# A change to a kernel

A Trainium2 kernel in Tile. Each change is traced through the code before it is run; then its result is given, and at the end why.

## The inputs

From the reference program:

~~~python
D_MODEL = 1024
BATCH = 1
SEQ = 512
DEPTH = 2
EPS = 1e-6
DA_HEADS = 8
DA_QK_DIM = 64
DA_V_DIM = 2 * DA_QK_DIM
DA_WIDTH = DA_HEADS * DA_V_DIM
Q_BLOCK = 128
ML_HEADS = 4
ML_QK_DIM = 128
ML_V_DIM = 256
ML_WIDTH = ML_HEADS * ML_V_DIM
ML_CHUNK = 128
CONV_WIDTH = 4
SG_GROUPS = 8
SG_CHUNK = 128
SG_WIDTH = 2 * D_MODEL
SG_GROUP_DIM = SG_WIDTH // SG_GROUPS
EVEN_SIZES = (
    DA_HEADS * 2 * DA_QK_DIM,
    DA_HEADS * 2 * DA_QK_DIM,
    DA_WIDTH,
    DA_WIDTH,
    2 * ML_HEADS * ML_QK_DIM,
    ML_WIDTH,
    ML_HEADS,
    ML_HEADS,
    ML_WIDTH,
    ML_WIDTH,
)
EVEN_IN = sum(EVEN_SIZES)
ODD_SIZES = (SG_WIDTH, SG_WIDTH, SG_WIDTH)
ODD_IN = sum(ODD_SIZES)
DEPTH_2 = 1
N_META = 16
CONV_WIDTH_2 = 3
D_CONV = D_MODEL
CONV_GROUPS = 16
SB_HEAD_DIM = 64
SB_HEADS = 16
D_ATTN = SB_HEADS * SB_HEAD_DIM
N_BRANCH = 2
D_IN = 3 * D_CONV + 3 * D_ATTN + N_BRANCH * D_MODEL
D_FF = 2816
RMS_EPS = 1e-6
_drawn_inputs = setup_inputs
def setup_inputs(seed=0):
    out = dict(first_inputs(seed))
    for name, value in second_inputs(seed + 1).items():
        if name != "x":
            out[name + "_2"] = value
    return out
def setup_inputs(seed=0):
    import zlib
    import numpy as np
    out = dict(_drawn_inputs(seed))
    spreads = {}
    factors = {'l0_b_igate': 64.0,
     'l0_conv_b': 3.16,
     'l0_lambda_q2': 5.565,
     'l0_lambda_k2': 27.493,
     'b_gate_2': 8.0,
     'l0_lambda_q1': 64.0,
     'l0_lambda_k1': 64.0}
    for name, (base, spread) in spreads.items():
        noise = np.random.default_rng([zlib.crc32(name.encode()), seed]).standard_normal(out[name].shape)
        drawn = base * np.exp(spread * noise) if base else spread * noise
        out[name] = __import__('jax').numpy.asarray(drawn.astype(out[name].dtype))
    for name, factor in factors.items():
        out[name] = (out[name] * factor).astype(out[name].dtype)
    return out
~~~

## The kernel

This version passes the check below. Parts that the changes do not touch are left out, as marked.

~~~python
import itertools
from contextlib import ExitStack
import concourse.bass as bass
import concourse.tile as tile
from concourse import mybir
from concourse._compat import with_exitstack
F32 = mybir.dt.float32
F32R = mybir.dt.float32r
BF16 = mybir.dt.bfloat16
AF = mybir.ActivationFunctionType
ALU = mybir.AluOpType
AX = mybir.AxisListType
PSUM = bass.MemoryType.PSUM
EPS = 1e-6
MARK = lambda n: None
NEG = -1.0e30
SET_LN_EXP = 6
SET_GELU = 11
SET_SIGMOID = 2
D = 1024
S = 512
KT = 8
META = 16
L2 = 528
Q0 = 12
NQ = 516
HQ = 258
FF = 2816
@with_exitstack
def kernel_body(ctx: ExitStack, tc: tile.TileContext, a, out):
    nc = tc.nc
    V, A, G, T = nc.vector, nc.scalar, nc.gpsimd, nc.tensor
    pp = ctx.enter_context(tc.tile_pool(name="pp", bufs=1, space=PSUM))
    dr = ctx.enter_context(tc.tile_pool(name="dr", bufs=1, space=bass.MemoryType.DRAM))
    const = ctx.enter_context(tc.tile_pool(name="const", bufs=1))
    xsp = ctx.enter_context(tc.tile_pool(name="xsp", bufs=18))
    wrp = ctx.enter_context(tc.tile_pool(name="wrp", bufs=3))
    wsp = ctx.enter_context(tc.tile_pool(name="wsp", bufs=3))
    nrm = ctx.enter_context(tc.tile_pool(name="nrm", bufs=1))
    last = {}
    def load_set(set_id, *after):
        ins = A.add_instruction(mybir.InstLoadActFuncSet(
            name=nc.get_next_instruction_name(), act_func_set_id=set_id,
            engine=mybir.EngineType.Activation, ins=[], outs=[]))
        for i in after:
            behind(ins, last[i])
        last["load"] = ins
    def behind(ins, other):
        tc.add_manual_dep(ins.ins, other.ins.name,
                          mybir.DependencyInfo(mybir.DependencyClass.NoSync, mybir.DependencyReason.DATA),
                          reason="functions")
    rings = {}
    def banks(**kinds):
        rings.clear()
        rings.update((kind, itertools.cycle(ids)) for kind, ids in kinds.items())
    def pst(kind, n=512, name="ps"):
        return pp.tile([128, n], F32, tag=f"b{next(rings[kind])}", name=name)
    banks(mm=(0, 1, 2), at=(3, 4, 5, 6, 7))
    def split(src, hi, lo):
        A.copy(hi, src)
        V.tensor_tensor(lo, src, hi.bitcast(F32), op=ALU.subtract)
    def split_scaled(src, sc, hi, lo):
        A.activation(hi, src, AF.Copy, scale=sc)
        V.scalar_tensor_tensor(lo, src, sc, hi.bitcast(F32), op0=ALU.mult, op1=ALU.subtract)
    def load_w(w, k0, nk, c0, ncol):
        raw = wrp.tile([128, nk, ncol], F32, tag="wraw", name="wraw")
        nc.sync.dma_start(raw, w[k0 * 128:(k0 + nk) * 128, c0:c0 + ncol].rearrange("(k p) c -> p k c", p=128))
        return raw
    def split_w(raw, pool=None, tag=""):
        pool = pool or wsp
        sh = list(raw.shape)
        hi = pool.tile(sh, F32R, tag="whi" + tag, name="whi")
        lo = pool.tile(sh, F32R, tag="wlo" + tag, name="wlo")
        split(raw, hi, lo)
        return hi, lo
    def mm3(ps, ah, al, bh, bl, first, last, **kw):
        T.matmul(ps, lhsT=ah, rhs=bh, start=first, stop=False, **kw)
        T.matmul(ps, lhsT=ah, rhs=bl, start=False, stop=False, **kw)
        T.matmul(ps, lhsT=al, rhs=bh, start=False, stop=last, **kw)
    def w_cols(w, c0, n):
        for c in range(c0, c0 + n, 128):
            yield split_w(load_w(w, 0, KT, c, 128))
    def proj(wt, xs, c0, n):
        ps = pst("mm", n)
        wh, wl = wt
        for k in range(KT):
            mm3(ps, wh[:, k, :], wl[:, k, :], xs[k][0][:, c0:c0 + n], xs[k][1][:, c0:c0 + n], k == 0, k == KT - 1)
        return ps
    def ctile(shape, dt=F32, name="c"):
        return const.tile(shape, dt, tag=name, name=name)
    MARK('init')
    load_set(SET_LN_EXP)
    ones = ctile([128, 128], name="ones")
    G.memset(ones, 1.0)
    ident = ctile([128, 128], name="ident")
    G.affine_select(ident, ones, pattern=[[1, 128]], compare_op=ALU.is_equal, fill=0.0, base=0, channel_multiplier=-1)
    identb = ctile([128, 128], BF16, name="identb")
    A.copy(identb, ident)
    epsc = ctile([128, 1], name="epsc")
    G.memset(epsc, EPS)
    def mask(name, n, base, cm, step, op, fill):
        m = ctile([128, 2, n], BF16, name=name)
        f = new_acc()[:, :n]
        G.memset(f, 0.0)
        G.affine_select(f, f, pattern=[[step, n]], compare_op=op, fill=fill, base=base, channel_multiplier=cm)
        for i in range(2):
            A.copy(m[:, i], f)
        return m
    vecs = [
# ... lines 110 to 114 left out
    CUTS = (0, 42, 115, 213)
# ... lines 116 to 121 left out
    def load_params(rows, c0, n, eng):
        for nm, m in vecs:
            if c0 <= col0[nm] < c0 + n:
                src = a[nm]
                if len(src.shape) == 3:
                    src = src.rearrange("o k c -> (o k) c")
                src = src.rearrange("k (r c) -> (k r) c" if len(src.shape) == 2 else "(r c) -> r c", c=128)
                r = col0[nm] - c0
                eng.dma_start(rows[r:r + m, :], src)
    def put_params(rows, c0, n):
        ps = pst("at", 128, "ps_p")
        T.transpose(ps[:, :n], rows[:n, :], ident[:n, :n])
        V.tensor_copy(pcol[:, c0:c0 + n], ps[:, :n])
    def pv(name, i):
        c = col0[name] + i
        return pcol[:, c:c + 1]
    hd = dr.tile([KT, 128, L2], F32, name="hd")
    h = [None] * KT
    def new_h(pool):
        for i in range(KT):
            h[i] = pool.tile([128, L2], F32, tag=f"h{i}", name=f"h{i}")
    def load_h(pool, c0, n):
        new_h(pool)
        for i in range(KT):
            nc.sync.dma_start(h[i][:, c0:c0 + n], hd[i][:, c0:c0 + n])
    def save_h(i, c0, n):
        nc.sync.dma_start(hd[i][:, c0:c0 + n], h[i][:, c0:c0 + n])
    def new_xs():
        return (xsp.tile([128, L2], F32R, tag="xs", name="xh"), xsp.tile([128, L2], F32R, tag="xs", name="xl"))
    def square_into(acc, src, c, first, add):
        if first:
            A.activation(acc[:, c], src, AF.Square)
        else:
            tag = "sq" if add is V else "sp"
            sq = nrm.tile([128, 272], F32, tag=tag, name="sq", bufs=2)[:, :c.stop - c.start]
            A.activation(sq, src, AF.Square)
            add.tensor_tensor(acc[:, c], acc[:, c], sq, op=ALU.add)
    def make_xs(i, x_, gname, c0, c, acc):
        hs = h[i][:, c0 + c.start:c0 + c.stop]
        split_scaled(hs, pv(gname, i), x_[0][:, c], x_[1][:, c])
        square_into(acc, hs, c, i == 0, G)
    def rsqrt_rows(ps, dst, width):
        A.activation(dst, ps, AF.Ln, scale=1.0 / width, bias=epsc[:ps.shape[0], 0:1])
        return A.activation(dst, dst, AF.Exp, scale=-0.5)
    def new_acc():
        return nrm.tile([128, L2], F32, tag="acc", name="acc", bufs=2)
    def stats_bc(acc, r, width, cuts, kind="at"):
        for c in cuts:
            ps = pst(kind, c.stop - c.start, "ps_st")
            T.matmul(ps, lhsT=ones, rhs=acc[:, c], start=True, stop=True)
            last["bc"] = rsqrt_rows(ps, r[:, c], width)
    def stats_tok(acc, r, width, ts):
        ps = pst("at", 4, "ps_rt")
        for t in ts:
            T.matmul(ps[:, t:t + 1], lhsT=acc[:, t * 128:(t + 1) * 128], rhs=ones[:, 0:1], start=True, stop=True)
        c = slice(ts[0], ts[-1] + 1)
        last["tok"] = rsqrt_rows(ps[:, c], r[:, c], width)
    def new_rb():
        return nrm.tile([128, L2], F32, tag="rbc", name="rbc", bufs=2)
    def new_rt():
        return nrm.tile([128, 4], F32, tag="rtok", name="rtok")
    def sigmoid_exp(d, pool, tag, bufs, n):
        s = pool.tile([128, n], F32, tag=tag, name="sg", bufs=bufs)
        V.tensor_scalar(s, d, -80.0, None, op0=ALU.max)
        A.activation(s, s, AF.Exp, scale=-1.0)
        A.activation(s, s, AF.Ln, bias=1.0)
        A.activation(s, s, AF.Exp, scale=-1.0)
        return s
    def evac_y(ps, yt, acc, i, c, gname):
        A.activation(yt[:, c], ps, AF.Copy, scale=pv(gname, i))
        for o in range(c.start, c.stop, 272):
            e = min(o + 272, c.stop)
            square_into(acc, ps[:, o - c.start:e - c.start], slice(o, e), i == 0, V)
    def post_norm(yo, acc, r, c, hc0, then):
        stats_bc(acc, r, D, [c], "pn")
        for i in range(KT):
            (G if i % 4 == 3 else V).tensor_tensor(yo[i][:, c], yo[i][:, c], r[:, c], op=ALU.mult)
            hs = h[i][:, hc0 + c.start:hc0 + c.stop]
            V.tensor_tensor(hs, hs, yo[i][:, c], op=ALU.add)
            then(i)
    HALVES = (slice(0, 256), slice(256, 512))
    kw = dict(skip_group_check=True)
    def out_proj(w, y, new_y, hp, yo, acc, gname, groups, order, done, ahead=False):
        HOLD = 8
# ... lines 206 to 209 left out
        def mms(gi, j, m, wh, wl, yh, yl, c):
            mc = slice(m * 128, (m + 1) * 128)
            mm3(state[gi][0][m][:, c], wh[:, mc], wl[:, mc], yh[:, c], yl[:, c], j == 0, j == 15,
                skip_group_check=gi == end)
        def step(gi, j):
            m0, ids = groups[gi]
            n = len(ids)
            if j == 0:
                state[gi] = [[pp.tile([128, S], F32, tag=f"b{b}", name="ps_o") for b in ids], None]
# ... lines 219 to 225 left out
            if keep:
                yh, yl = hp.tile([128, S], F32R, tag=f"yh{j}", name="yh"), new_y(F32R)
# ... lines 228 to 257 left out
    wif = nrm.tile([128, 272], F32, tag="sp", name="wif", bufs=2)[:, :KT * 8].rearrange("p (k c) -> p k c", k=KT)
    sp = tc.alloc_tile_pool(name="start", bufs=1)
    rb, rt = new_rb(), new_rt()
    prow = [sp.tile([128, 128], F32, tag=f"prow{i}", name=f"prow{i}") for i in range(2)]
    xt = [sp.tile([128, D], F32, tag=f"xt{t}", name=f"xt{t}") for t in range(4)]
# ... lines 263 to 273 left out
    ps = pst("at", 128, "ps_p")
    T.transpose(ps[:, :KT], prow[1][:KT, :], ident[:KT, :KT])
    V.tensor_copy(pg, ps[:, :KT])
    xs = [new_xs() for _ in range(KT)]
    ss = sp.tile([128, 4], F32, tag="ss", name="ss")
    hdt = hd.rearrange("k p c -> p k c")
    for t in range(4):
        c = slice(t * 128, (t + 1) * 128)
        sqx = sp.tile([128, D], F32, tag="sqx", name="sqx")
        A.activation(sqx, xt[t], AF.Square, accum_out=ss[:, t:t + 1])
        rsqrt_rows(ss[:, t:t + 1], rt[:, t:t + 1], D)
        hs = sp.tile([128, KT, 128], F32, tag="hs", name="hs", bufs=2)
        for j in range(2):
# ... lines 287 to 292 left out
            V.tensor_copy(hs[:, 4 * j:4 * j + 4, :], ps.rearrange("p (a b) -> p a b", a=4))
        nc.sync.dma_start(hdt[:, :, META + t * 128:META + (t + 1) * 128], hs)
    ps = pst("at", S, "ps_rb")
    for t in range(4):
        dg = sp.tile([128, 128], F32, tag="dg", name="dg", bufs=2)
        G.tensor_scalar(dg, ident, rt[:, t:t + 1], None, op0=ALU.mult)
        T.matmul(ps[:, t * 128:(t + 1) * 128], lhsT=ones, rhs=dg, start=True, stop=True)
    rb = rb[:, :S]
    A.copy(rb, ps)
    put_params(prow[0], 0, CUTS[1])
    sp.release()
    def tok_proj(w, c0, xs, raw=None):
        halves = [split_w(raw[k // 4] if raw else load_w(w, k, 4, c0, 256)) for k in (0, 4)]
        for t in range(4):
            ps = pst("mm", 256, "ps_v")
            for k in range(KT):
                wh, wl = halves[k // 4]
                c = slice(t * 128, (t + 1) * 128)
                mm3(ps, xs[k][0][:, c], xs[k][1][:, c], wh[:, k % 4, :], wl[:, k % 4, :], k == 0, k == KT - 1)
            yield t, ps
    w = a["l0_w_in"]
    with ExitStack() as l0:
        yp = l0.enter_context(tc.tile_pool(name="y0", bufs=16, reuse_waits="tile"))
        y = {}
        def new_y(dt=F32):
            return yp.tile([128, S], dt, tag="y", name="y")
        lp = tc.alloc_tile_pool(name="ml", bufs=1, reuse_waits="tile")
        rp = tc.alloc_tile_pool(name="mlr", bufs=1, side="right", reuse_waits="tile")
        late = {"so", "zs", "zg", "nt", "rd", "cols"}
        def lt(tag, bufs=1, n=S, dt=F32, p=128, name=None):
            return (rp if tag in late else lp).tile([p, n] if isinstance(n, int) else [p] + list(n), dt, tag=tag, name=name or tag, bufs=bufs)
        def v_proj(c0):
            vh = lt("vh", 2, (4, 256), F32R)
            vl = lt("vl", 2, (4, 256), F32R)
            for t, ps in tok_proj(w, c0, xs):
                split_scaled(ps, rt[:, t:t + 1], vh[:, t, :], vl[:, t, :])
            return vh, vl
        def silu_gate(ps):
            z = lt("t", 2)
            V.tensor_tensor(z, ps, rb, op=ALU.mult)
            sg = sigmoid_exp(z, lp, "sg", 3, S)
            G.tensor_tensor(sg, sg, z, op=ALU.mult)
            return sg
# ... lines 336 to 340 left out
        G.affine_select(selc, selc, pattern=[[1, 4], [0, 128]], compare_op=ALU.is_equal, fill=0.0, base=0,
                        channel_multiplier=-1)
        A.copy(sel, selc)
        m_st = lt("m_st", n=(4, 128), dt=BF16)
        mf = lt("dm", 1, (4, 128))
        G.memset(mf, 0.0)
        G.affine_select(mf, mf, pattern=[[0, 4], [1, 128]], compare_op=ALU.is_ge, fill=-NEG, base=0,
                        channel_multiplier=-1)
        A.copy(m_st, mf)
        wifh, wifl = (new_acc().bitcast(F32R)[:, :KT * 36].rearrange("p (k c) -> p k c", k=KT) for _ in range(2))
        for x_ in (wifh, wifl):
# ... lines 352 to 355 left out
        ps = pst("st", S, "ps_g")
# ... lines 357 to 367 left out
        A.activation(lf, lf, AF.Exp, scale=-1.0)
        A.activation(lf, lf, AF.Ln, bias=1.0)
# ... lines 370 to 389 left out
        A.activation(em, em, AF.Exp, scale=-1.0)
        ps = pst("at", 64, "ps_ac").rearrange("p (i a b) -> p i a b", i=4, a=4)
        for i, src in enumerate((ig, em, iw)):
            for c in range(4):
                T.transpose(ps[:, i, c, :], src[:, c * 128:(c + 1) * 128], ident[:4, :4])
        ends = iw.rearrange("p (c l) -> p c l", c=4)[:, :, 127]
        for hd_ in range(4):
            T.matmul(ps[:, 3, hd_, :], lhsT=selc[:, hd_, :], rhs=ends, start=True, stop=True)
        cols = lt("cols", n=(4, 4, 4))
        V.tensor_copy(cols, ps)
# ... lines 400 to 402 left out
        VW = 258
        vbuf = [[lt(f"v{i}{p}", n=(4, VW), dt=F32R) for p in "hl"] for i in range(2)]
        for vh, vl in vbuf:
            for x_ in (vh, vl):
                G.memset(x_[:, :, 256:].bitcast(F32), 0.0)
            A.copy(vh[:, :, 256:257], ones[:, :4].rearrange("p (a b) -> p a b", a=4))
        def qk_proj(c0, ti, nm):
            ps = proj(next(w_cols(w, c0, 128)), xs, 0, S)
# ... lines 411 to 422 left out
        def others():
            for c0, c1 in zip(CUTS[1:], CUTS[2:]):
                rows = new_acc()[:, :128]
                load_params(rows, c0, c1 - c0, nc.sync)
                put_params(rows, c0, c1 - c0)
            V.tensor_scalar(da_g, pv("l0_da_head_g", 0), 1.0 - (0.8 - 0.6), None, op0=ALU.mult)
            hm = new_rb()[:, :KT * META].rearrange("p (a b) -> p a b", a=KT)
            for j in range(2):
                mt = new_acc()[:META, :512]
                nc.sync.dma_start(mt, a["meta_tokens_2"][:, j * 512:(j + 1) * 512])
                ps = pst("at", 4 * META, "ps_m").rearrange("p (a b) -> p a b", a=4)
                for i in range(4):
                    T.transpose(ps[:, i, :], mt[:, i * 128:(i + 1) * 128], ident[:META, :META])
                V.tensor_copy(hm[:, 4 * j:4 * j + 4, :], ps)
            nc.sync.dma_start(hdt[:, :, :META], hm)
            la = new_acc()[0:1, :]
            for i, nm in enumerate(("l0_lambda_q1", "l0_lambda_q2", "l0_lambda_k1", "l0_lambda_k2")):
# ... lines 440 to 446 left out
            ps = pst("at", 4, "ps_lam")
            T.matmul(ps[:, 0:1], lhsT=ones[0:1, :], rhs=lamr[:, 3:4], start=True, stop=True)
            V.tensor_copy(nlam, ps[:, 0:1])
        def sig_(e):
            A.activation(e, e, AF.Exp, scale=-1.0)
            A.activation(e, e, AF.Ln, bias=1.0)
            A.activation(e, e, AF.Exp, scale=-1.0)
        for hd_ in range(4):
            vh, vl = vbuf[hd_ % 2]
            for t, ps in tok_proj(w, 5120 + 256 * hd_, xs, None if hd_ else wv0):
                split_scaled(ps, rt[:, t:t + 1], vh[:, t, :256], vl[:, t, :256])
            qh, ql, _ = qk_proj(4096 + 128 * hd_, hd_, "q")
            kh, kl, kf = qk_proj(4608 + 128 * hd_, 4 + hd_, "k")
            ps = pst("st", S, "ps_bc")
            for i, src in enumerate((mrh, mrl)):
                T.matmul(ps, lhsT=sel[:, hd_, :], rhs=src, start=i == 0, stop=False)
            T.matmul(ps, lhsT=identb, rhs=m_st.rearrange("p a b -> p (a b)"), start=False, stop=True)
            dm = lt("dm", 1)
            for c in range(4):
# ... lines 466 to 468 left out
            for c in range(4):
                cs = slice(c * 128, (c + 1) * 128)
                mm3(ps[:, cs], kh[:, cs], kl[:, cs], qh[:, cs], ql[:, cs], True, True)
            st_ = lt("st", 1)
            V.scalar_tensor_tensor(st_, ps, 128.0 ** -0.5, dm, op0=ALU.mult, op1=ALU.mult)
# ... lines 474 to 483 left out
            for c in range(4):
                cs = slice(c * 128, (c + 1) * 128)
                pi = pst("nd", VW, "ps_i")
                mm3(pi, sth[:, cs], stl[:, cs], vh[:, c, :], vl[:, c, :], True, True)
                A.copy(nt[:, c, :], pi)
                if c > 0:
                    px = pst("nd", VW, "ps_x")
                    mm3(px, qh[:, cs], ql[:, cs], ch, cl, True, True)
                    V.scalar_tensor_tensor(nt[:, c, :], px, icol[:, c, hd_:hd_ + 1], nt[:, c, :], op0=ALU.mult, op1=ALU.add)
                if c < 3:
                    pc = pst("cs", VW, "ps_c")
                    mm3(pc, kwh[:, c, :], kwl[:, c, :], vh[:, c, :], vl[:, c, :], True, True)
                    cf = lt("cf", 2, VW)
                    if c == 0:
# ... lines 498 to 535 left out
        lp = tc.alloc_tile_pool(name="da", bufs=1, reuse_waits="tile")
        rp.release()
        rp = tc.alloc_tile_pool(name="dar", bufs=1, side="right", reuse_waits="tile")
        late = {"ah", "sq", "sh"}
        banks(mm=(0, 1), sc=(2, 3, 4), pt=(5, 6), po=(7,))
        onesr = lt("onesr", 1, 128, F32R)
        A.copy(onesr, ones)
        streams = {nm: w_cols(w, base, D) for nm, base in (("q", 0), ("k", 1024), ("z", 3072))}
        halves = slice(0, 64), slice(64, 128)
        for hd_ in range(8):
# ... lines 546 to 554 left out
            V.tensor_tensor(t_, proj(next(streams["k"]), xs, 0, S), rb, op=ALU.mult)
            k_, kl = [lt(f"k{c}", 2, dt=F32R) for c in range(2)], lt("kl", 2, dt=F32R)
            for c, r in enumerate(halves):
                for r2 in halves:
                    A.copy(k_[c][r2], t_[r])
                V.tensor_tensor(kl[r], t_[r], k_[c][r].bitcast(F32), op=ALU.subtract)
            kz = lt("kz", 2, 256, F32R)
            for r in halves:
                G.tensor_copy(kz[r], kl[64:, :256].bitcast(F32))
            if j == 0:
                vh, vl = v_proj(2048 + 128 * hd_)
# ... lines 566 to 568 left out
            def block(x_, s, q0, nq):
                o, d = q0 * (q0 + 1) // 2 + s, q0 + 1
                return x_.rearrange("p (a b) -> p a b", b=128)[:, o:o + d * (nq - 1) + 1:d, :]
            for qb in range(4):
# ... lines 573 to 577 left out
                for c0 in range(0, 2, nm):
# ... lines 579 to 581 left out
                    for c in cs:
                        r = halves[c]
                        T.matmul(ps[:, c - c0], lhsT=q[c][:, qs], rhs=k_[c][:, :n], start=c == c0, stop=False, **kw)
                        if c > c0:
                            T.matmul(ps[:, c - c0], lhsT=q[c][:, qs], rhs=kz[:, :n], start=False, stop=False, **kw)
                        else:
                            T.matmul(ps[:, c - c0], lhsT=q[c][r, qs], rhs=kl[r, :n], start=False, stop=False, **kw)
                    T.matmul(ps[:, :, qs], lhsT=identb, rhs=m_qs[:, :nm], start=False, stop=True, **kw)
                    V.tensor_reduce(sm[:, c0:c0 + nm], ps, op=ALU.max, axis=AX.X, negate=True)
                    for c in cs:
                        A.activation(e[:, c - c0], ps[:, c - c0], AF.Exp, bias=sm[:, c:c + 1],
# ... lines 593 to 624 left out
        with tc.tile_pool(name="h1", bufs=1, reuse_waits="tile") as hp:
            load_h(hp, META, S)
            yo = [hp.tile([128, S], F32, tag=f"yo{i}", name=f"yo{i}") for i in range(KT)]
            acc, acc2 = new_acc(), new_acc()
            rn, rb, rt = new_rb(), new_rb(), new_rt()
            xs = []
            def done(c):
                if not xs:
                    xs.extend(new_xs() for _ in range(KT))
                banks(at=(0,), pn=(1,))
                post_norm(yo, acc, rn, c, META, lambda i: make_xs(i, xs[i], "l1_pre_g", META, c, acc2))
                for i in range(KT):
                    save_h(i, META + c.start, c.stop - c.start)
                if c.start:
                    last["tok0"] = last["tok"]
                stats_tok(acc2, rt, D, range(c.start // 128, c.stop // 128))
            out_proj(a["l0_w_out"], y, new_y, hp, yo, acc, "l0_post_g", ((0, (0, 1)), (2, (2, 3)), (4, (4, 5, 6, 7))),
                     [*range(8, 16), *range(8)], done, True)
    MARK('L1')
    w = a["l1_w_in"]
# ... lines 645 to 647 left out
    with ExitStack() as l1:
        yp = l1.enter_context(tc.tile_pool(name="y1", bufs=16))
        y = {}
        def new_y(dt=F32):
            return yp.tile([128, S], dt, tag="y", name="y")
        with tc.tile_pool(name="l1", bufs=1) as lp:
            def lt(tag, bufs=1, n=S, dt=F32, p=128, name=None):
                return lp.tile([p, n] if isinstance(n, int) else [p] + list(n), dt, tag=tag, name=name or tag, bufs=bufs)
# ... lines 656 to 662 left out
            triu = lt("triu", 1, 128)
            G.affine_select(triu, ones, pattern=[[1, 128]], compare_op=ALU.is_ge, fill=0.0, base=0, channel_multiplier=-1)
            brow = lt("brow", 1, 1024, p=1)
            G.dma_start(brow, a["l1_b_spatial"].rearrange("(o g) t -> o (g t)", o=1))
            bsp = lt("bsp", 1, (8, 128))
            for i in range(2):
                ps = pst("at", S, "ps_b")
                T.matmul(ps, lhsT=ones[0:1, :], rhs=brow[:, i * 512:(i + 1) * 512], start=True, stop=True)
                A.copy(bsp[:, i * 4:(i + 1) * 4, :].rearrange("p a b -> p (a b)"), ps)
            rv = lt("rv", 1, 4)
            V.tensor_reduce(rv, ssq, op=ALU.add, axis=AX.X)
            load_set(SET_LN_EXP, "gelu")
            rsqrt_rows(rv, rv, 2048)
            stats_bc(acc2, rb, D, [slice(0, S)])
            load_set(SET_GELU, "bc")
            MARK('L1b')
            banks(mm=(2, 3, 4), at=(0, 1, 5, 6, 7))
            for g in range(8):
# ... lines 681 to 688 left out
                uw = w_cols(w, 256 * g, 256)
                zw = w_cols(w, 4096 + 256 * g, 256)
                vs = []
                for m in range(2):
                    vh, vl = lt("vh", 2, (4, 128), F32R), lt("vl", 2, (4, 128), F32R)
                    gc = pv("l1_sg_norm_g", 2 * g + m)
                    t_ = lt("vs", 4, (4, 128))
                    for t0 in (0, 2):
                        ps = pst("at", S, "ps_vs").rearrange("p (a b c) -> p a b c", a=2, b=2)
                        for i in range(2):
                            t = t0 + i
                            vc = slice(m * 128, (m + 1) * 128)
                            split_scaled(gv[g][:, t, vc], rv[:, t:t + 1], vh[:, t, :], vl[:, t, :])
                            T.matmul(ps[:, i].rearrange("p b c -> p (b c)"), lhsT=vh[:, t, :], rhs=w2, start=True, stop=False)
                            T.matmul(ps[:, i, 0, :], lhsT=vl[:, t, :], rhs=w2[:, :128], start=False, stop=True)
                        x_ = t_[:, t0:t0 + 2, :]
                        V.scalar_tensor_tensor(x_, ps[:, :, 0, :], gc, bsp[:, g:g + 1, :].to_broadcast([128, 2, 128]),
                                               op0=ALU.mult, op1=ALU.add)
                        V.scalar_tensor_tensor(x_, ps[:, :, 1, :], gc, x_, op0=ALU.mult, op1=ALU.add)
                    vs.append(t_.rearrange("p a b -> p (a b)"))
                for m in range(2):
                    ps = proj(next(uw), xs, 0, S)
                    u = lt("u", 2)
                    V.tensor_tensor(u, ps, rb, op=ALU.mult)
                    A.activation(u, u, AF.Gelu_apprx_tanh)
                    G.tensor_tensor(vs[m], vs[m], u, op=ALU.mult)
                for m in range(2):
                    ps = proj(next(zw), xs, 0, S)
                    z, th = lt("z", 2), lt("th", 2)
                    V.tensor_tensor(z, ps, rb, op=ALU.mult)
                    last["tanh"] = A.activation(th, z, AF.Tanh, scale=0.5)
                    V.scalar_tensor_tensor(th, th, 1.0, z, op0=ALU.add, op1=ALU.mult)
                    y[2 * g + m] = new_y()
                    V.scalar_tensor_tensor(y[2 * g + m], th, 0.5, vs[m], op0=ALU.mult, op1=ALU.mult)
        MARK('L1out')
        load_set(SET_LN_EXP, "tanh")
        with tc.tile_pool(name="h2", bufs=1, reuse_waits="tile") as hp:
            load_h(hp, 0, L2)
            yo = [hp.tile([128, S], F32, tag=f"yo{i}", name=f"yo{i}") for i in range(KT)]
            acc, acc2 = new_acc(), new_acc()
            rn, rb = new_rb(), new_rb()
            xs = []
            def done(c):
                if not xs:
                    xs.extend(new_xs() for _ in range(KT))
                banks(at=(0,), pn=(1,))
                c2 = slice(c.start + META if c.start else 0, c.stop + META)
                post_norm(yo, acc, rn, c, META, lambda i: make_xs(i, xs[i], "g_pre_mix_2", 0, c2, acc2))
                for i in range(KT):
                    save_h(i, c2.start, c2.stop - c2.start)
                stats_bc(acc2, rb, D, [c2])
            out_proj(a["l1_w_out"], y, new_y, hp, yo, acc, "l1_post_g", ((0, (0, 1, 5, 6)), (4, (2, 3, 4, 7))), range(16), done)
    w = a["w_in_2"][0]
    with ExitStack() as b2:
        my = b2.enter_context(tc.tile_pool(name="my", bufs=1, reuse_waits="tile"))
        banks(mm=(2, 3, 4, 5, 6, 7), at=(0, 1))
        def proj2(wt, xs, c0, hn):
            return [proj(wt, xs, c0, hn), proj(wt, xs, c0 + hn, hn)]
        def evac_r(pss, c0, hn, dst):
            for i, ps in enumerate(pss):
                V.tensor_tensor(dst[:, i * hn:(i + 1) * hn], ps, rb[:, c0 + i * hn:c0 + (i + 1) * hn], op=ALU.mult)
        def tt(tag, bufs):
            return my.tile([128, L2], F32, tag=tag, name=tag, bufs=bufs)
        MARK('MXatt')
        def ring(tag, dt=F32):
            return my.tile([128, NQ], dt, tag=tag, name=tag, bufs=KT)
        of, yc = [], []
        mx = tc.alloc_tile_pool(name="mxa", bufs=1, reuse_waits="tile")
        def mt_(tag, bufs=1, n=S, dt=F32, p=128):
            return mx.tile([p, n] if isinstance(n, int) else [p] + list(n), dt, tag=tag, name=tag, bufs=bufs)
        MR, M1 = 112, 48
        xsm = mt_("xm", 1, (KT, MR), F32R)
        accm = mt_("e", 4)[:, :M1]
        G.memset(xsm.bitcast(F32), 0.0)
        G.memset(accm, 1.0)
        for r in (0, 32):
            G.tensor_copy(accm[:, r:r + META], acc2[:, :META])
            for i in range(KT):
                for r2, y_ in zip((0, 64), xs[i]):
                    G.tensor_copy(xsm[:, i, r + r2:r + r2 + META], y_[:, :META].bitcast(F32))
        rt = new_rt()
        stats_tok(acc2[:, META:], rt, D, range(4))
        ps = pst("at", 1, "ps_rm")
        T.matmul(ps[:M1, :], lhsT=accm, rhs=ones[:, 0:1], start=True, stop=True)
        rtm = mt_("rtm", 1, 1)
        rsqrt_rows(ps[:M1, :], rtm[:M1, :], D)
        tri = mt_("tri", 1, 128, F32R)
        triq = mt_("triq", 1, MR, F32R, MR)
        nones = mt_("nones", 1, 128, F32R)
        sums = [mt_(f"sums{hh}", 1, MR, F32R) for hh in range(2)]
        m_st = mt_("m_st", 1, (2, 128), BF16)
        m_qm = mt_("m_qm", 1, (2, 4), BF16, MR)
        f = mt_("e", 4)
        G.memset(f[:, :256], -1.0)
        A.copy(nones, f[:, :128])
        G.affine_select(f[:, 128:256], f[:, :128], pattern=[[-1, 128]], compare_op=ALU.is_ge, fill=0.0, base=0,
                        channel_multiplier=1)
        A.copy(tri, f[:, 128:256])
        G.memset(triq.bitcast(F32), 0.0)
        for r in (0, 32, 64, 96):
            A.copy(triq[r:r + META, r:r + META], f[0:META, 128:128 + META])
        for hh, x_ in enumerate(sums):
            G.memset(x_.bitcast(F32), 0.0)
            for r in (0, 64):
                A.copy(x_[:, r + 32 * hh:r + 32 * hh + META], f[:, :META])
        G.memset(f[:, 256:512], 0.0)
        G.affine_select(f[:, 256:384], f[:, 256:384], pattern=[[1, 128]], compare_op=ALU.is_gt, fill=NEG, base=0,
                        channel_multiplier=-1)
        for i in range(2):
            A.copy(m_st[:, i], f[:, 256:384])
        fq = f[:, 384:392].rearrange("p (a b) -> p a b", a=2)
        G.affine_select(fq, fq, pattern=[[0, 2], [1, 4]], compare_op=ALU.is_gt, fill=NEG, base=Q0,
                        channel_multiplier=-1)
        for r in (0, 64):
            A.copy(m_qm[r:r + 32], fq[:32])
        A.copy(m_qm[32:64], fq[:32])
        A.copy(m_qm[96:], fq[:META])
        vbuf = [[mt_(f"v{i}{p}", 1, (4, 3, 64), F32R) for p in "hl"] for i in range(3)]
        vm = [mt_(f"vm{i}", 1, 256, F32R, MR) for i in range(2)]
        km = [[mt_(f"km{i}{p}", 1, MR, F32R) for p in "hl"] for i in range(3)]
        kz = [mt_(f"kz{i}", 1, 128, F32R) for i in range(2)]
        for x_ in kz + vm + [x_ for v_ in vbuf + km for x_ in v_]:
            G.memset(x_.bitcast(F32), 0.0)
        def values(g):
            ws = [split_w(load_w(w, k, 4, 5120 + 256 * g, 256)) for k in (0, 4)]
            for t in range(5):
                ps = pst("mm", 256, "ps_v")
                mr = 128 if t < 4 else MR
                for k in range(KT):
                    wh, wl = (x_[:, k % 4, :] for x_ in ws[k // 4])
                    if t < 4:
                        c = slice(META + t * 128, META + (t + 1) * 128)
                        mm3(ps[:mr], *(x_[:, c] for x_ in xs[k]), wh, wl, k == 0, k == KT - 1)
                    else:
                        for i, x_ in enumerate((wh, wl)):
                            T.matmul(ps[:mr], lhsT=xsm[:, k, :], rhs=x_, start=k + i == 0, stop=k + i == KT)
                if t < 4:
                    for j in range(2):
                        vh, vl = (x_[:, t, 0::2, :] for x_ in vbuf[(2 * g + j) % 3])
                        split_scaled(ps[:, 128 * j:128 * j + 128].rearrange("p (b d) -> p b d", b=2),
                                     rt[:, t:t + 1], vh, vl)
                else:
                    vs = mt_("aw", 1)[:M1, :256]
                    A.copy(vs, ps[64:mr])
                    V.tensor_tensor(vs, vs, ps[:M1], op=ALU.add)
                    for hh in range(2):
                        r = slice(32 * hh, 32 * hh + META)
                        src, vh, vl = (x_[slice(r_.start, r_.stop), :].rearrange("p (a b d) -> p a b d", a=2, b=2)[:, :, hh, :]
                                       for x_, r_ in ((vs, r), (vm[g % 2], r), (vm[g % 2], slice(r.start + 64, r.stop + 64))))
                        split_scaled(src, rtm[r, :], vh, vl)
        rows = slice(0, 64), slice(64, 128)
        def soft(ps, p=128, n=S):
            V.tensor_scalar(ps, ps, 80.0, None, op0=ALU.min)
            e = mt_("e", 4)[:p, :n]
            A.activation(e, ps, AF.Exp)
            A.activation(e, e, AF.Ln, bias=1.0)
            eh, el = mt_("eh", 4, S, F32R)[:p, :n], mt_("el", 4, S, F32R)[:p, :n]
            V.tensor_copy(eh, e)
            V.tensor_tensor(el, e, eh.bitcast(F32), op=ALU.subtract)
            return e, eh, el
        def weights(ps, p=128, n=S):
            a_ = mt_("aw", 1)[:p, :n]
            last["exp"] = A.activation(a_, ps, AF.Exp)
            ah, al = mt_("ah", 2, S, F32R)[:p, :n], mt_("al", 2, S, F32R)[:p, :n]
            split(a_, ah, al)
            return ah, al
        def minus(ps, m_, sp, c0, n):
            for x_ in sp:
                T.matmul(ps, lhsT=m_, rhs=x_[:, c0:c0 + n], start=False, stop=False, **kw)
        kw_, qw_, bw, cw, hw = (w_cols(w, o, D) for o in (4096, 3072, 0, 1024, 2048))
        def conv(m):
            cc = tt("t1", 2)[:, :NQ]
            evac_r(proj2(next(cw), xs, Q0, HQ), Q0, HQ, cc)
            hc = tt("t2", 1)[:, :NQ]
            evac_r(proj2(next(hw), xs, Q0, HQ), Q0, HQ, hc)
            G.tensor_tensor(cc, cc, hc, op=ALU.mult)
            V.tensor_scalar(hc, cc, pv("conv_w_mix_2", 16 + m), None, op0=ALU.mult)
            for tp in (1, 2):
                V.scalar_tensor_tensor(hc[:, tp:], cc[:, :NQ - tp], pv("conv_w_mix_2", (2 - tp) * 8 + m), hc[:, tp:],
                                       op0=ALU.mult, op1=ALU.add)
            yc.append(ring("yc"))
            evac_r(proj2(next(bw), xs, Q0, HQ), Q0, HQ, yc[m])
            V.tensor_tensor(yc[m], yc[m], hc, op=ALU.mult)
        two = []
        for m in range(KT):
            kt = tt("t1", 2)
            evac_r(proj2(next(kw_), xs, 0, 264), 0, 264, kt)
            k2 = [mt_(f"k{hh}", 2, L2, F32R) for hh in range(2)]
            for hh, r in enumerate(rows):
                A.copy(k2[hh][r], kt[r])
                V.tensor_tensor(k2[hh][rows[1 - hh]], kt[r], k2[hh][r].bitcast(F32), op=ALU.subtract)
            qt = tt("t2", 1)[:, :NQ]
            evac_r(proj2(next(qw_), xs, Q0, HQ), Q0, HQ, qt)
            qh, ql = mt_("qh", 2, NQ, F32R), mt_("ql", 2, NQ, F32R)
            split_scaled(qt, 0.125, qh, ql)
            q2 = [new_acc().bitcast(F32R)[:, :NQ] for hh in range(2)]
            for hh, r in enumerate(rows):
                A.copy(q2[hh][r], qh[r].bitcast(F32))
                V.tensor_copy(q2[hh][rows[1 - hh]], qh[r].bitcast(F32))
            if m % 2 == 0:
                values(m // 2)
            if m == 0:
                banks(mm=(2, 3, 4), zm=(0,), z2=(1,), po=(5,), ab=(6, 7))
            vh, vl = vbuf[m % 3]
            G.tensor_copy(kz[m % 2][64:], k2[1][64:, META + 256:META + 384].bitcast(F32))
            for i, x_ in enumerate(km[m % 3]):
                for hh, r in enumerate(rows):
                    for r2 in (0, 64):
                        G.tensor_copy(x_[r, r2 + 32 * hh:r2 + 32 * hh + META], k2[hh][rows[hh ^ i], :META].bitcast(F32))
            def scores(ps, hh, b, start):
                r = rows[hh]
                ks = slice(META + 128 * b, META + 128 * b + 128)
                qs = slice(4 + 128 * b, NQ)
                T.matmul(ps, lhsT=k2[hh][:, ks], rhs=q2[hh][:, qs], start=start, stop=False, **kw)
                if hh == 1 and b == 2:
                    T.matmul(ps, lhsT=kz[m % 2], rhs=ql[:, qs], start=False, stop=False, **kw)
                else:
                    T.matmul(ps, lhsT=k2[hh][r, ks], rhs=ql[r, qs], start=False, stop=False, **kw)
            def causal(ps, blocks):
                ps = ps.rearrange("p (a b) -> p a b", b=128)[:, blocks]
                T.matmul(ps, lhsT=identb, rhs=m_st[:, :ps.shape[1]], start=False, stop=True, **kw)
            ms = slice(128 * (m % 2), 128 * (m % 2) + 128)
            vmm = vm[m // 2 % 2][:, ms]
            def pv_meta(ps, ah, al, first, last, vmm=vmm):
                T.matmul(ps, lhsT=vmm, rhs=ah, start=first, stop=False, **kw)
                T.matmul(ps, lhsT=vmm[:M1], rhs=al[:M1], start=False, stop=last, **kw)
            pm = pst("zm", S, "ps_zm")
            mm3(pm[:MR], *km[m % 3], qh[:, 4:], ql[:, 4:], True, True, **kw)
            pc = pst("z2", S, "ps_z2")
            scores(pc[:, :256], 0, 2, True)
            scores(pc[:, 256:], 1, 2, False)
            causal(pc, slice(0, 4, 2))
            sc = soft(pc)
            _, emh, eml = soft(pm[:MR], MR)
            minus(pm[:MR], triq, (emh, eml), 0, S)
            po_first = [True]
            po = None
            def pv_(n0, a_, c0, hh, b):
                for l_, r_ in ((vh, 0), (vh, 1), (vl, 0)):
                    T.matmul(po[:, n0:], lhsT=l_[:, b, hh:hh + 2, :].rearrange("p a d -> p (a d)"), rhs=a_[r_][:, c0:c0 + S - n0], start=po_first[0],
                             stop=False, **kw)
                    po_first[0] = False
            for hh in range(2):
                ps = pst("ab", S, "ps_z13")
                scores(ps[:, 384:], hh, 3, True)
                scores(ps[:, :384], hh, 1, False)
                causal(ps, slice(0, 4, 3))
                e, eh, el = soft(ps)
                ps0 = pst("ab", S, "ps_z0")
                scores(ps0, hh, 0, True)
                causal(ps0, slice(0, 1))
                e0, e0h, e0l = soft(ps0)
# ... lines 941 to 946 left out
                G.tensor_tensor(e[:, 256:384], e[:, 256:384], e[:, 384:], op=ALU.add)
                gh, gl = mt_("eh", 4, S, F32R), mt_("el", 4, S, F32R)
                V.tensor_copy(gh[:, :384], e[:, :384])
                V.tensor_tensor(gl[:, :384], e[:, :384], gh[:, :384].bitcast(F32), op=ALU.subtract)
                minus(ps0, tri, (e0h, e0l), 0, S)
                minus(ps0[:, 128:], nones, (gh, gl), 0, 384)
                G.tensor_tensor(e0[:, 128:], e0[:, 128:], e[:, :384], op=ALU.add)
                gh, gl = mt_("eh", 4, S, F32R), mt_("el", 4, S, F32R)
                V.tensor_copy(gh, e0)
                V.tensor_tensor(gl, e0, gh.bitcast(F32), op=ALU.subtract)
                minus(pm[:MR], sums[hh], (gh, gl), 0, S)
                ab = weights(ps)
                if po is None:
# ... lines 960 to 965 left out
            for hh in range(2):
                pv_(256, ac, 256 * hh, hh, 2)
            am = weights(pm[:MR], MR)
            pv_meta(po, *am, False, True)
            of.append(ring("of"))
            A.copy(of[m][:, 4:], po)
            two.append((*km[m % 3], qh[:, :4], ql[:, :4], pv_meta))
            if m % 2:
                pm = pst("zm", 8, "ps_zq")
                for j, t_ in enumerate(two):
                    mm3(pm[:MR, 4 * j:4 * j + 4], *t_[:4], j == 0, False, **kw)
                T.matmul(pm[:MR], lhsT=identb[:MR, :MR], rhs=m_qm.rearrange("p a b -> p (a b)"), start=False,
                         stop=True, **kw)
                _, emh, eml = soft(pm[:MR], MR, 8)
                minus(pm[:MR], triq, (emh, eml), 0, 8)
                ah, al = weights(pm[:MR], MR, 8)
                pq = pst("po", 8, "ps_oq")
                for j, t_ in enumerate(two):
                    c = slice(4 * j, 4 * j + 4)
                    t_[4](pq[:, c], ah[:, c], al[:, c], True, True)
                    A.copy(of[m - 1 + j][:, :4], pq[:, c])
                two = []
            if m:
# ... lines 989 to 992 left out
        mx = tc.alloc_tile_pool(name="mx", bufs=1, reuse_waits="tile")
        part = [mx.tile([128, NQ], F32, tag=f"part{i}", name=f"part{i}") for i in range(KT)]
        def split_into(tag, src, spare=False):
            for i, x_ in enumerate(src):
                hi = mx.tile([128, NQ], F32R, tag="hi", name="hi", bufs=16)
                if spare and i == 0:
                    lo = mx.tile([128, NQ], F32R, tag="spare" + tag, name="lo")
                else:
                    lo = ring(tag, F32R)
                split(x_, hi, lo)
                yield hi, lo
        ot, yc = list(split_into("of", of, True)), list(split_into("yc", yc, True))
        def gated(gate_c0, bi, wp, src, emit):
            gw = w_cols(w, gate_c0, D)
            pw = w_cols(wp, 0, D)
            for m in range(KT):
                gt = tt("t1", 2)[:, :NQ]
                evac_r(proj2(next(gw), xs, Q0, HQ), Q0, HQ, gt)
                last["sigmoid"] = A.activation(gt, gt, AF.Sigmoid, bias=pv("b_gate_2", bi * 8 + m))
                emit(m, proj2(next(pw), src, 0, HQ), gt)
        def emit_attn(m, pss, sg):
            for i, ps in enumerate(pss):
                V.tensor_tensor(part[m][:, i * HQ:(i + 1) * HQ], ps, sg[:, i * HQ:(i + 1) * HQ], op=ALU.mult)
        def emit_conv(m, pss, sg):
            for i, ps in enumerate(pss):
                s_ = slice(i * HQ, (i + 1) * HQ)
                V.tensor_tensor(sg[:, s_], ps, sg[:, s_], op=ALU.mult)
            G.tensor_tensor(part[m], part[m], sg, op=ALU.add)
# ... lines 1021 to 1027 left out
        mo = tc.alloc_tile_pool(name="mo", bufs=1, reuse_waits="tile")
        mg = list(split_into("of", part))
        yo = [mx.tile([128, NQ], F32, tag=f"part{i}", name=f"yo{i}") for i in range(KT)]
        h[:] = [ring("yc") for i in range(KT)]
        for i in range(KT):
            nc.sync.dma_start(h[i], hd[i][:, Q0:])
        acc, acc2 = new_acc(), new_acc()
        rn, rb = new_rb(), new_rb()
        banks(mm=(2, 3, 4, 5), at=(0,), pn=(1,))
        wo = a["w_out_2"][0]
        HM = 5
# ... lines 1039 to 1045 left out
        xs = []
        for c in halves:
            for m in range(HM, KT):
                evac_y(proj(ow[m - HM], mg, c.start, HQ), yo[m], acc, m, c, "g_post_mix_2")
            if not xs:
                xs.extend(new_xs() for _ in range(KT))
            post_norm(yo, acc, rn, c, 0, lambda i: make_xs(i, xs[i], "g_pre_ffn_2", 0, c, acc2))
            for i in range(KT):
                nc.sync.dma_start(hd[i][:, Q0 + c.start:Q0 + c.stop], h[i][:, c])
            stats_bc(acc2, rb, D, [c])
        mo.release()
        mx.release()
# ... lines 1058 to 1060 left out
    with ExitStack() as ff:
        fp = ff.enter_context(tc.tile_pool(name="fp", bufs=2))
        act = [fp.tile([128, S], F32, tag=f"act{i}", name=f"act{i}", bufs=1) for i in range(22)]
        gpb = fp.tile([128, D], F32, tag="gpb", name="gpb", bufs=1)
        ht = [fp.tile([128, D], F32, tag=f"ht{t}", name=f"ht{t}", bufs=1) for t in range(4)]
        def residual(i):
            hl = fp.tile([128, S], F32, tag="hl", name="hl")
            nc.sync.dma_start(hl, hd[i][:, META:])
            ps = pst("at", S, "ps_h")
            for t in range(4):
                T.transpose(ps[:, t * 128:(t + 1) * 128], hl[:, t * 128:(t + 1) * 128], ident)
            for t in range(4):
                V.tensor_copy(ht[t][:, i * 128:(i + 1) * 128], ps[:, t * 128:(t + 1) * 128])
        def gain(i):
            grow = fp.tile([128, S], F32, tag="hl", name="grow")
            nc.sync.dma_start(grow[0:1, :S], a["g_post_ffn_2"][:, i * 512:(i + 1) * 512])
            ps = pst("at", S, "ps_gb")
            T.matmul(ps, lhsT=ones[0:1, :], rhs=grow[0:1, :S], start=True, stop=True)
            A.copy(gpb[:, i * 512:(i + 1) * 512], ps)
        wu = a["w_up_gate_2"][0]
        uw, gw = w_cols(wu, 0, FF), w_cols(wu, FF, FF)
        for m in range(22):
            wt = next(uw)
            u = fp.tile([128, NQ], F32, tag="u", name="u")
# ... lines 1085 to 1087 left out
            cv = fp.tile([128, S], F32, tag="cv", name="cv")
# ... lines 1089 to 1105 left out
        pss = [[pp.tile([128, S], F32, tag=f"b{(2 + 2 * t + i) % 8}", name="ps_d") for i in range(2)] for t in range(4)]
        def down(k, t, ah, al, wh, wl, cols=range(2)):
            for i in cols:
                cs = slice(i * 512, (i + 1) * 512)
                mm3(pss[t][i], ah[:, t * 128:(t + 1) * 128], al[:, t * 128:(t + 1) * 128], wh[:, cs], wl[:, cs],
                    k == 0, k == 21)
# ... lines 1112 to 1122 left out
        for t in range(4):
            sq = fp.tile([128, S], F32, tag="sqd", name="sq")
            ss = fp.tile([128, 3], F32, tag="ss", name="ss")
# ... lines 1126 to 1131 left out
            for i in range(2):
                cs = slice(i * 512, (i + 1) * 512)
                o_ = fp.tile([128, S], F32, tag="u", name="o_")
# ... lines 1135 to 1137 left out
_INS = [
# ... lines 1139 to 1144 left out
def kernel(**inputs):
# ... lines 1146 to 1150 left out
    for name in _INS:
        arr = _np.ascontiguousarray(inputs[name])
        arrays[f"in_{name}_dram"] = arr
        aps[name] = nc.dram_tensor(f"in_{name}_dram", arr.shape, mybir.dt.from_np(arr.dtype), kind="ExternalInput").ap()
    out = nc.dram_tensor("out_0_dram", (1, S, D), F32, kind="ExternalOutput").ap()
    with tile.TileContext(nc, schedule_with_timeline_sim=True) as tc:
        kernel_body(tc, aps, out)
    r = _run(nc, [arrays], core_ids=[0])
    return r.results[0]["out_0_dram"]
~~~

## The check

Each version is built for the chip and then run in the instruction-level simulator with its race detector on. The run must end, and the outputs must be finite and agree with the reference within bounds. A version can fail by a data race, a semaphore race, a deadlock, NaN or inf, wrong values, a read of memory that it has not written, or a refusal by the build. The simulator fills memory that was never written with NaN and refuses most reads of bytes that still belong to an earlier tile. Tile gives a tile its slot at its first write; tiles of one tag take their slots in the order in which the code first writes them, while other ready work may be reordered; a deadlock over slots is found when the kernel is built.

## Change 1, to the kernel above

~~~diff
--- before.py
+++ after.py
@@ -756,20 +756,22 @@
         mx = tc.alloc_tile_pool(name="mxa", bufs=1, reuse_waits="tile")
         def mt_(tag, bufs=1, n=S, dt=F32, p=128):
             return mx.tile([p, n] if isinstance(n, int) else [p] + list(n), dt, tag=tag, name=tag, bufs=bufs)
-        MR, M1 = 112, 48
+        MR, M1 = 128, 48
         xsm = mt_("xm", 1, (KT, MR), F32R)
-        accm = mt_("e", 4)[:, :M1]
+        accm = mt_("e", 4)[:, :64]
         G.memset(xsm.bitcast(F32), 0.0)
         G.memset(accm, 1.0)
-        for r in (0, 32):
-            G.tensor_copy(accm[:, r:r + META], acc2[:, :META])
-            for i in range(KT):
-                for r2, y_ in zip((0, 64), xs[i]):
-                    G.tensor_copy(xsm[:, i, r + r2:r + r2 + META], y_[:, :META].bitcast(F32))
+        def twice(dst, src):
+            dst = dst.rearrange("p (a b) -> p a b", a=2)[:, :, :META]
+            G.tensor_copy(dst, src[:, :META].unsqueeze(1).to_broadcast([128, 2, META]))
+        for i in range(KT):
+            for r, y_ in zip((0, 64), xs[i]):
+                twice(xsm[:, i, r:r + 64], y_.bitcast(F32))
+        twice(accm, acc2)
         rt = new_rt()
         stats_tok(acc2[:, META:], rt, D, range(4))
         ps = pst("at", 1, "ps_rm")
-        T.matmul(ps[:M1, :], lhsT=accm, rhs=ones[:, 0:1], start=True, stop=True)
+        T.matmul(ps[:M1, :], lhsT=accm[:, :M1], rhs=ones[:, 0:1], start=True, stop=True)
         rtm = mt_("rtm", 1, 1)
         rsqrt_rows(ps[:M1, :], rtm[:M1, :], D)
         tri = mt_("tri", 1, 128, F32R)
@@ -802,12 +804,12 @@
         for r in (0, 64):
             A.copy(m_qm[r:r + 32], fq[:32])
         A.copy(m_qm[32:64], fq[:32])
-        A.copy(m_qm[96:], fq[:META])
+        A.copy(m_qm[96:], fq[:32])
         vbuf = [[mt_(f"v{i}{p}", 1, (4, 3, 64), F32R) for p in "hl"] for i in range(3)]
         vm = [mt_(f"vm{i}", 1, 256, F32R, MR) for i in range(2)]
         km = [[mt_(f"km{i}{p}", 1, MR, F32R) for p in "hl"] for i in range(3)]
         kz = [mt_(f"kz{i}", 1, 128, F32R) for i in range(2)]
-        for x_ in kz + vm + [x_ for v_ in vbuf + km for x_ in v_]:
+        for x_ in kz + vm + [x_ for k_ in km for x_ in k_] + [x_[:, :, 1] for v_ in vbuf for x_ in v_]:
             G.memset(x_.bitcast(F32), 0.0)
         def values(g):
             ws = [split_w(load_w(w, k, 4, 5120 + 256 * g, 256)) for k in (0, 4)]
~~~

### Trace

1. The hunks, in order.
- Hunk 1a: `MR` goes from 112 to 128; `M1` stays 48. This resizes `xsm` [128, 8, MR], `triq` [MR, MR], `sums` [128, MR], `m_qm` [MR, 2, 4], `vm` [MR, 256], `km` [128, MR], every `pm[:MR]` and, at t=4, `ps[:mr]`.
- Hunk 1b: `accm` (tag "e") widens from 48 to 64 columns.
- Hunk 1c: the GpSimd copies into `xsm` and `accm` become `twice`, one broadcast copy per pair.
- Hunk 1d: the `ps_rm` matmul takes `accm[:, :M1]`.
- Hunk 2a: `m_qm[96:]` is filled from `fq[:32]`.
- Hunk 2b: the zeroing of `vbuf` shrinks to `x_[:, :, 1]`.

2. `twice` on `xsm`. `xsm[:, i, r:r + 64]` split with a=2 is [128, 2, 32], cut to [128, 2, 16]. For r=0 columns 0-15 and 32-47 get the hi tile; for r=64 columns 64-79 and 96-111 get the lo tile. The old loop wrote r + r2 = 0, 64, 32, 96 with the same tiles. For i=7, r=64 the slice ends at 128, inside the new width. Columns 112-127 are covered by `G.memset(xsm.bitcast(F32), 0.0)`. Source and destination are SBUF, 128 partitions on dim 0, the repeat is a step of 0 on a free dim of the source. The destination is now an F32R view, the source F32. Do the bytes change? These are hi/lo values already written through F32R tiles; `V.tensor_copy(q2[hh][...], qh[r].bitcast(F32))` shows the pairing, and `G.tensor_copy(kz[r], kl[64:, :256].bitcast(F32))` shows it on GpSimd. The old line also wrote `xsm` as F32R, so dtypes are unaltered.

3. `accm`. `G.memset(accm, 1.0)` covers 64 columns; `twice(accm, acc2)` writes 0-15 and 32-47. `lhsT=accm[:, :M1]` is [128, 48], output `ps[:M1, :]` has 48 partitions: shapes agree. Columns 16-31 sum to 128, so `rsqrt_rows` is finite. Memset then copy on one tile is a write-after-write on the same partitions, which Tile tracks.

4. `values`, trip t=4. Now `mr = MR = 128`. The matmul `lhsT=xsm[:, k, :]` is [128, 128] and writes `ps[:128]`, 256 columns of one "mm" bank; `start` at k+i=0, `stop` at k+i=8 (k=7, i=1). Partitions 0-15 and 32-47 hold hi products, 64-79 and 96-111 lo products, the rest zero. The evacuation lines are not in the diff:
`vs = mt_("aw", 1)[:M1, :256]`
`A.copy(vs, ps[64:mr])`
`vs` has 48 partitions. Before, `ps[64:112]` had 48. Now `ps[64:128]` has 64. Does the source still match the destination? It does not: [64, 256] into [48, 256]. The Trainium skill, page "SBUF — State Buffer", states that a compute instruction carries one count of active channels and takes operand partitions from dim 0 alone. One ScalarE copy therefore cannot encode 64 input partitions with 48 output partitions. The old constants satisfied MR − 64 = M1; the new give 128 − 64 = 64 ≠ 48. The line is reached at m=0 through `if m % 2 == 0: values(m // 2)`, on t=4, while the kernel is being traced, before any simulation. This is an ill-formed operand pair on every schedule.

5. Is anything between the changed lines and that copy able to absorb it? `mt_("aw", 1)` is [128, 512]; the slice `[:M1, :256]` fixes 48 rows. `ps` is `pst("mm", 256, "ps_v")`, [128, 256], so `64:128` is in bounds and is not clipped. The next line, `V.tensor_tensor(vs, vs, ps[:M1], op=ALU.add)`, is 48 on all sides. The mismatch stands in the copy alone.

6. `triq` and `sums`. `G.memset(triq.bitcast(F32), 0.0)` covers [128, 128]; copies land at r = 0, 32, 64, 96, last block 96-111. `sums` is zeroed whole; columns written are r + 32·hh: 0, 64 for hh=0 and 32, 96 for hh=1. New rows and columns 112-127 are zero. `minus(pm[:MR], triq, ...)` contracts 128 rows of `emh`, which `soft(pm[:MR], MR)` writes on 128 partitions.

7. `pm[:MR]`. `km` is zeroed whole, [128, 128]; copies end at column 64+32+16 = 112. `mm3(pm[:MR], *km, qh[:, 4:], ql[:, 4:], True, True)` writes all 128 partitions by 512 columns, one bank; rows 112-127 score 0. `soft` gives ln 2, `weights` gives exp(0) = 1, both finite. In `pv_meta`, `lhsT=vmm` is [128, 128], and `vm` rows 112-127 are zero from the memset, so those weights of 1 add nothing. The quadrants written were four before (112 rounds up to 128) and are four now, so the written-bits cover the same region.

8. `m_qm`. `m_qm[96:]` is 32 partitions and `fq[:32]` is 32. With 0-31, 64-95 and 32-63 from the earlier copies, all 128 rows are written before `lhsT=identb[:MR, :MR], rhs=m_qm...` reads them. Rows 112-127 take `fq` rows 16-31: 12 − p + j > 0 fails for p ≥ 16, j ≤ 3, so they hold NEG. `soft` yields exp = 0, ln 1 = 0, weight 0. Finite and inert.

9. `vbuf`. Each tile is [128, 4, 3, 64]; only block 1 is now zeroed. `values` writes `x_[:, t, 0::2, :]`, blocks 0 and 2, for t = 0..3 into buffer (2g + j) % 3: g=0 fills 0, 1; g=1 fills 2, 0; g=3 fills 0, 1. Reader m takes `vbuf[m % 3]`: m=0 reads 0, m=1 reads 1, m=2 reads 2 after `values(1)`, m=7 reads 1. `pv_` reads `l_[:, b, hh:hh + 2, :]`, blocks 0-1 or 1-2, all written by then. The memset of `x_[:, :, 1].bitcast(F32)` is a strided 4-byte view with contiguous runs of 64. The removed zeroing carried only write ordering that Tile regenerates from the new first writers. The other `pv_` calls sit in lines left out (960-965).

10. Space. Growth per partition: `xsm` 8·16·4 = 512 B, `triq` 64 B, `sums` 128 B, `km` 6·64 = 384 B, about 1.1 KiB; `vm` and `m_qm` grow only in partitions. The total cannot be formed from the printed lines.

11. Weighing. Steps 2, 3 and 6-9 close: new rows are zero, masked or written. One fault is certain: `A.copy(vs, ps[64:mr])` pairs 48 output partitions with 64 input partitions once MR is 128. It arises at trace time in `values(0)`, ahead of any race, NaN or value comparison. A space overflow, if any, would fall in the same class. Should the builder take the count from the output, rows 64-111 would be copied and values would be right; that is the remaining chance of a pass. The forecast is a refusal by the build.

Verdict before the run: the build refuses it (chance of passing: 5 in 100).

### Result

The version was refused by the build.

~~~text
AssertionError: tensor_copy partition size mismatch: AP[0] has 48 partitions, AP[1] has 64 partitions
  line 1159, in kernel: kernel_body(tc, aps, out)
  line 891, in kernel_body: values(m // 2)
  line 834, in values: A.copy(vs, ps[64:mr])
~~~

## Trying a fix

Step 4 found this fault: `A.copy(vs, ps[64:mr])` at line 834 pairs AP[0], the 48 partitions of `vs`, with AP[1], the 64 of `ps[64:128]`. A repair must end the source at 64 + `M1`, so that `MR` stays 128.

~~~diff
--- before.py
+++ after.py
@@ -832,5 +832,5 @@
                 else:
                     vs = mt_("aw", 1)[:M1, :256]
-                    A.copy(vs, ps[64:mr])
+                    A.copy(vs, ps[64:64 + M1])
                     V.tensor_tensor(vs, vs, ps[:M1], op=ALU.add)
                     for hh in range(2):
~~~

The source becomes `ps[64:112]`, 48 partitions as before the change, and it still holds all the lo products. Rows 112-127 of `ps` are zero and need no reader. The remaining risks are the space total, about 1.1 KiB more per partition, a view that `twice` asks for on a bitcast tile, and a left-out line that relies on the full zeroing of `vbuf` or on 112 rows. The printed uses of `MR` all agree at 128, so a pass is likely. Chance of passing: 84 in 100.

The patched version was refused by the build.

~~~text
ValueError: Not enough space for pool "mxa" with 81.4375 kb per partition, max_allocated=0 in MemoryType.SB. There was 80.59375 kb per partition left
  Pool allocated at kernel.py:756
  line 1159, in kernel: kernel_body(tc, aps, out)
~~~

### A second try, on top of the first

The first fault is gone: line 834 passes, and the space risk it hid now shows. Pool "mxa" needs 81.4375 kb per partition and 80.59375 are left, 864 B short. `MR` at 128 sets it off, adding 512 B for `xsm`, 64 for `triq`, 128 for `sums` and 384 for `km`: 1,088 B, so 80.375 fitted before. A repair must free 864 B while `twice` and `m_qm[96:]` keep their 128. Two of the six `km` tiles of 512 B give 1,024. A pair's `km` is last read at odd `m`, by the `mm3` over `two`, before trip `m + 1` writes. Two sets therefore suffice for a pair, and `qh`, held in the same `two`, already has two slots. Reverting `xsm` would undo the change.

~~~diff
--- before.py
+++ after.py
@@ -808,5 +808,5 @@
         vbuf = [[mt_(f"v{i}{p}", 1, (4, 3, 64), F32R) for p in "hl"] for i in range(3)]
         vm = [mt_(f"vm{i}", 1, 256, F32R, MR) for i in range(2)]
-        km = [[mt_(f"km{i}{p}", 1, MR, F32R) for p in "hl"] for i in range(3)]
+        km = [[mt_(f"km{i}{p}", 1, MR, F32R) for p in "hl"] for i in range(2)]
         kz = [mt_(f"kz{i}", 1, 128, F32R) for i in range(2)]
         for x_ in kz + vm + [x_ for k_ in km for x_ in k_] + [x_[:, :, 1] for v_ in vbuf for x_ in v_]:
@@ -894,5 +894,5 @@
             vh, vl = vbuf[m % 3]
             G.tensor_copy(kz[m % 2][64:], k2[1][64:, META + 256:META + 384].bitcast(F32))
-            for i, x_ in enumerate(km[m % 3]):
+            for i, x_ in enumerate(km[m % 2]):
                 for hh, r in enumerate(rows):
                     for r2 in (0, 64):
@@ -916,5 +916,5 @@
                 T.matmul(ps, lhsT=vmm[:M1], rhs=al[:M1], start=False, stop=last, **kw)
             pm = pst("zm", S, "ps_zm")
-            mm3(pm[:MR], *km[m % 3], qh[:, 4:], ql[:, 4:], True, True, **kw)
+            mm3(pm[:MR], *km[m % 2], qh[:, 4:], ql[:, 4:], True, True, **kw)
             pc = pst("z2", S, "ps_z2")
             scores(pc[:, :256], 0, 2, True)
@@ -972,5 +972,5 @@
             of.append(ring("of"))
             A.copy(of[m][:, 4:], po)
-            two.append((*km[m % 3], qh[:, :4], ql[:, :4], pv_meta))
+            two.append((*km[m % 2], qh[:, :4], ql[:, :4], pv_meta))
             if m % 2:
                 pm = pst("zm", 8, "ps_zq")
~~~

The pool falls by 1 kb to 80.4375, under 80.59375 with 160 B to spare. Every trip rewrites the same blocks of `km`, so the zeros elsewhere stay valid, and Tile orders the rewrite behind the pair's matmuls. The remaining risks are a left-out line that indexes `km` by 3, a new schedule that meets a slot deadlock, and a view that `twice` asks for and the build refuses. None looks likely, so a pass is expected. Chance of passing: 86 in 100.

The patched version passed the check.

The run confirms both parts together: equal partition counts in the copy and a pool that fits; it was not run on a chip. It does not test the `km` hunks without the copy edit, or show another 864 B saving. The patch cures both faults for the check and keeps `MR` at 128. It gives up the third `km` set, so trip 2's writes to set 0 wait for the `mm3` over `two` with j = 0 in trip 1, the last that reads that set.

## Why change 1 failed

The rule that decides the first fault is stated by the message: both operands of the copy must have the same partition count. The Trainium skill, page "SBUF — State Buffer", agrees: a compute instruction carries one count of active channels. The same copy stands in the passing kernel, where MR = 112 protected it, since 112 − 64 = 48 = `M1`.

The second fault has its own rule: the tiles of a pool, each tag's size times its `bufs`, must fit in the bytes per partition left at its allocation. The message about pool "mxa" states it. Widening a free dimension costs bytes in every tag whose largest tile, padded, grows by it. Before the change the pool had 224 B to spare, and the wider tiles took 1,088. Tiles that grew only in partitions, `vm` and `m_qm`, cost nothing.

On a chip. The build refuses this version, so no program exists and nothing reaches a chip.

The trace in hindsight. Step 4 decided the first refusal. The message settles the doubt of step 11: the builder does not take the count from the output.

Step 10 held the second. Its growth of about 1.1 KiB was right, and the total that it could not form from the printed lines came with the second message. Step 11 mentioned an overflow only as a possibility of the same class; it was real, and the copy's refusal hid it.

Step 9 rested partly on left-out `pv_` calls. The patched version keeps the narrowed `vbuf` zeroing, `twice` and the rows and columns 112-127 of steps 6 to 8, and it passes, so these hold together under the check; none was run alone.

To carry over. When a change alters a constant that sizes the partition dimension, recount both operands of every unchanged instruction whose slices use it, above all where source and destination are cut by different constants, as `ps[64:mr]` and `[:M1]` are. Where the same constant also sizes a free dimension, add up the bytes per partition: a growth whose room is unknown is an open risk of refusal, and the first refusal can hide it.
